# A change to a kernel

A Trainium2 kernel in Tile for eight cores. Each change is traced through the code before it is run; then its result is given, and at the end why.

## The inputs

From the reference program:

~~~python
D_MODEL = 1024
BATCH = 1
SEQ = 256
DEPTH = 2
CHUNK = 64
EPS = 1e-6
N_BRANCHES = 2
D_CONV = D_MODEL
CONV_KERNEL = 31
D_POOL = D_MODEL
POOL_WINDOWS = (2, 4, 8, 16)
N_POOL_GROUPS = len(POOL_WINDOWS)
POOL_GROUP = D_POOL // N_POOL_GROUPS
D_IN = 2 * D_CONV + D_POOL + N_BRANCHES * D_MODEL
N_MOD = 6
PEER_HEADS = 8
PEER_NKEYS = 128
PEER_EXPERTS = PEER_NKEYS * PEER_NKEYS
PEER_DKEY = 256
PEER_DHALF = PEER_DKEY // 2
PEER_TOPK = 16
PEER_BLOCK = 128
kernel_name = "hybrid_gated_conv_pool_peer_encoder"
_drawn_inputs = setup_float32
def setup_float32(seed: int = 0) -> dict:
    key = jax.random.key(0)
    ks = jax.random.split(key, 24)
    f32 = jnp.float32
    L, D = DEPTH, D_MODEL
    nrm = lambda k, shape, s: jax.random.normal(k, shape, f32) * s
    return {
        "x": nrm(ks[0], (BATCH, SEQ, D), 1.0),
        "c": nrm(ks[1], (BATCH, D), 1.0),
        "ada_w": nrm(ks[2], (L, D, N_MOD * D), 0.5 * D ** -0.5),
        "ada_b": nrm(ks[3], (L, N_MOD * D), 0.02),
        "norm1_g": 1.0 + nrm(ks[4], (L, D), 0.05),
        "w_in": nrm(ks[5], (L, D, D_IN), D ** -0.5),
        "b_in": nrm(ks[6], (L, D_IN), 0.02),
        "conv_w": nrm(ks[7], (L, CONV_KERNEL, D_CONV), CONV_KERNEL ** -0.5),
        "conv_b": nrm(ks[8], (L, D_CONV), 0.02),
        "conv_ln_g": 1.0 + nrm(ks[9], (L, D_CONV), 0.05),
        "conv_ln_b": nrm(ks[10], (L, D_CONV), 0.02),
        "w_conv_out": nrm(ks[11], (L, D_CONV, D), D_CONV ** -0.5),
        "pool_w": nrm(ks[12], (L, N_POOL_GROUPS, POOL_GROUP, POOL_GROUP), POOL_GROUP ** -0.5),
        "pool_scale": 0.5 + nrm(ks[13], (L, D_POOL), 0.1),
        "w_out": nrm(ks[14], (L, D, D), D ** -0.5),
        "b_out": nrm(ks[15], (L, D), 0.02),
        "norm2_g": 1.0 + nrm(ks[16], (L, D), 0.05),
        "peer_wq": nrm(ks[17], (L, D, PEER_HEADS * PEER_DKEY), D ** -0.5),
        "peer_keys": nrm(ks[18], (L, PEER_HEADS, 2, PEER_NKEYS, PEER_DHALF), PEER_DHALF ** -0.5),
        "peer_u": nrm(ks[19], (L, PEER_EXPERTS, D), D ** -0.5),
        "peer_v": nrm(ks[20], (L, PEER_EXPERTS, D), 1.0),
        "final_g": 1.0 + nrm(ks[21], (D,), 0.05),
    }
def setup_float32(seed=0):
    import zlib
    import numpy as np
    out = dict(_drawn_inputs(seed))
    spreads = {}
    factors = {'b_in': 3.423, 'conv_b': 2.781, 'conv_ln_b': 3.377}
    for name, (base, spread) in spreads.items():
        noise = np.random.default_rng([zlib.crc32(name.encode()), seed]).standard_normal(out[name].shape)
        drawn = base * np.exp(spread * noise) if base else spread * noise
        out[name] = __import__('jax').numpy.asarray(drawn.astype(out[name].dtype))
    for name, factor in factors.items():
        out[name] = (out[name] * factor).astype(out[name].dtype)
    return out
def setup_inputs():
    return {k: jnp.asarray(v).astype(jnp.bfloat16) for k, v in setup_float32(0).items()}
~~~

## The kernel

This version passes the check below. Parts that the changes do not touch are left out, as marked.

~~~python
import numpy as np
import ml_dtypes
from concourse import mybir
import concourse.bass as bass
BF = mybir.dt.bfloat16
F32 = mybir.dt.float32
H16 = mybir.dt.float16
I32 = mybir.dt.int32
A = mybir.AluOpType
F = mybir.ActivationFunctionType
X = mybir.AxisListType.X
RG = [list(range(8))]
# ... lines 13 to 43 left out
def kernel(tc, ins, outs):
    nc = tc.nc
    ins = {k: v[tuple(slice(None) for _ in v.shape)] for k, v in ins.items()}
# ... lines 47 to 49 left out
    oh_d = nc.inline_tensor(np.eye(8, dtype=np.float32), name="onehots")
# ... lines 51 to 69 left out
    with ExitStack() as es:
        cp = es.enter_context(tc.sbuf_pool(name="const", bufs=1))
        wp = es.enter_context(tc.sbuf_pool(name="w", bufs=1))
# ... lines 73 to 75 left out
        def ps(tag, shape, dt=F32, bufs=2):
            return pp.tile(shape, dt, name=tag, tag=tag, bufs=bufs)
# ... lines 78 to 81 left out
        def after(name):
            later(lambda: gate_by.append(marks[name]), name)
# ... lines 84 to 103 left out
        def load_ada(l, hs=(0, 1, 2)):
            if "ada" not in W[l]:
                W[l]["ada"] = wp.tile([128, 6144], BF, name=f"ada{l}", tag="ada")
            for h in hs:
                q = slice(2048 * h, 2048 * h + 2048)
                ld(W[l]["ada"][:, q], ins["ada_w"][l][:, q], 512 * KB)
        def load_win(l, ns=(0, 1, 2, 3)):
            if "win" not in W[l]:
                W[l]["win"] = wp.tile([128, 4, 8, 128], BF, name=f"win{l}", tag="win")
# ... lines 113 to 119 left out
        def load_wpp(l):
            src = ins["w_in"][l].rearrange("(k p) (j q) -> p k j q", p=128, q=1024)
            t = wp.tile([128, 8, 256], BF, name=f"wpp{l}", tag="wn", bufs=2)
            ld(t[:], src[:, :, 2, bass.ds((pid // 2) * 256, 256)], 512 * KB)
            W[l]["wpp"] = t
            t = wp.tile([128, 2, 128], BF, name=f"plw{l}", tag="plw", bufs=1)
            ld(t[:], ins["pool_w"][l, 0].rearrange("(h p) q -> p h q", p=128), 64 * KB)
            W[l]["plw"] = t
        def load_sq(l, nm, key):
            t = wp.tile([128, 8, 128], BF, name=f"{nm}{l}", tag=nm, bufs=1)
# ... lines 130 to 133 left out
        def load_wq(l):
            t = wp.tile([128, 8, 256], BF, name=f"wq{l}", tag="wn", bufs=2)
            ld(t[:], ins["peer_wq"][l].rearrange("(k p) q -> p k q", p=128), 512 * KB)
            W[l]["wq"] = t
            t = wp.tile([128, 2, 128], BF, name=f"keys{l}", tag="keys", bufs=1)
            ld(t[:], ins["peer_keys"][l, 0].rearrange("s n k -> n s k"), 64 * KB)
            W[l]["keys"] = t
        def load_u(l, i):
            t = wp.tile([128, 1024], BF, name=f"un{l}_{i}", tag="un", bufs=6)
            ld(t[:], ins["peer_u"][l, i * 128 : (i + 1) * 128, :], 256 * KB)
            W[l].setdefault("un", []).append(t)
        def load_v(l, i):
            t = wp.tile([128, 1024], BF, name=f"v{l}_{i}", tag="v", bufs=16)
            ld(t[:], ins["peer_v"][l, i * 128 : (i + 1) * 128, :], 256 * KB)
            W[l].setdefault("v", []).append(t)
        spq = []
        def later(fn, *need):
            spq.append((fn, need))
# ... lines 152 to 168 left out
        def table(f):
            S.activation(dmy[:], dmy[:], f)
# ... lines 171 to 177 left out
        table(F.Sigmoid)
        xnat = []
        for b in range(2):
            t = wp.tile([128, 1024], BF, name=f"xnat{b}", tag="v", bufs=16)
            ld(t[:], ins["x"][0, b * 128 : (b + 1) * 128, :], 256 * KB)
            xnat.append(t)
        pid = nc.sync.partition_id()
        load_win(0, (0, 1))
        for l in range(2):
            rowload(
                "b", "b_in", ins["b_in"][l].rearrange("(j q) -> j q", q=1024)[:, bass.ds(pid * 128, 128)], 5, q=dma
            )
        load_wpp(0)
        load_win(0, (2, 3))
        lim[0] = 1024 * KB
        blob_t = cp.tile([128, blob.shape[1]], I32, name="blob")
        load_ada(0, (1, 2))
        oh = cp.tile([128, 8], F32, name="oh")
        xin = cp.tile([128, 2, 128], BF, name="xin")
        dma(xin[:], ins["x"][0].rearrange("(b p) d -> p b d", p=128)[:, :, bass.ds(pid * 128, 128)])
        dma(oh[:], oh_d[bass.ds(pid, 1), :].broadcast_to([128, 8]))
        load_wq(0)
        ld(blob_t[:], blob_d[:], 400 * KB)
        for i in range(4):
            load_u(0, i)
        lim[0] = 1024 * KB
        band = cp.tile([128, 2, 256], BF, name="band")
        ld(band[:], band_d[bass.ds(pid // 2, 1)].rearrange("o (h p) t -> p (o h) t", p=128), 128 * KB)
        load_sq(0, "wco", "w_conv_out")
        load_u(0, 4)
        load_u(0, 5)
        load_sq(0, "wo", "w_out")
        for i in range(6, 10):
            later(lambda i=i: load_u(0, i), f"u0_{i - 6}")
        later(lambda: load_ada(1), "mod0")
        later(lambda: load_win(1, (0, 1)), "z0")
        for i in (10, 11):
            later(lambda i=i: load_u(0, i), f"u0_{i - 6}")
        after("pl00")
        later(lambda: lim.__setitem__(0, 768 * KB))
        for i in range(12, 16):
            later(lambda i=i: load_u(0, i), f"u0_{i - 6}")
        for i in range(8):
# ... lines 221 to 229 stand in the diff
            for f in fns:
                later(f)
            for i in vs:
                later(lambda i=i: load_v(1, i), "v0_1")
            for i in us:
                later(lambda i=i: load_u(1, i), f"u0_{i + 10}" if i < 6 else f"u1_{i - 6}")
        later_l1("g01", (0, 1), ())
        later_l1("ob00", (2, 3), ())
# ... lines 238 to 250 stand in the diff
        iot = blob_t[:, 0:256]
        cmpt = blob_t[:, 256:512].bitcast(BF)
        iob = blob_t[:, 512:576].bitcast(BF)
        iota8 = cp.tile([128, 128, 8], BF, name="iota8")
        codes = blob_t[:, 576 : 576 + NCELL]
        def tile_i(shape, dt, name, tag=None, bufs=1):
            return ip.tile(shape, dt, name=name, tag=tag or name, bufs=bufs)
        class Chan:
            def __init__(self, l):
                R = self.R = {}
                p = "r_"
                if l == 0:
                    xa = tile_i([128, 2, 8, 128], H16, "xga")
                    self.xga = xa
                    R["sga0"] = tile_i([128, 8, 1], F32, "sga0")
                    R["sga1"] = tile_i([128, 8, 1], F32, "sga1")
                else:
                    xo = tile_i([128, 2, 8, 128], BF, "xo", "x0")
                    R["sgf0"] = tile_i([128, 8, 1], F32, "sgf0")
                    R["sgf1"] = tile_i([128, 8, 1], F32, "sgf1")
                if l == 0:
                    R["s4"] = tile_i([128, 8, 4], F32, f"s4g{l}", "s4g")
                    R["s4n"] = tile_i([128, 8, 2], F32, "s4n")
                    R["sgb"] = tile_i([128, 8, 2], F32, f"sgb{l}", "sgb")
                    for n in ("sv", "y", "xgb"):
                        R[n] = tile_i([128, 8, 256], H16, f"{n}g{l}", f"{n}g")
                else:
                    R["s41"] = tile_i([128, 8, 2], F32, f"s4g{l}", "s4g")
                    for b in range(2):
                        R[f"sgb{b}"] = tile_i([128, 8, 1], F32, f"sgb{l}{b}")
                    for n in ("sv", "y", "xgb"):
                        R[n] = tile_i([128, 2, 8, 128], H16, f"{n}g{l}", f"{n}g")
                for b in range(2):
                    R[f"pr{b}"] = tile_i([16, 3, 8, 16], F32, f"pr{l}{b}", f"pr{b}")
                    R[f"gr{b}"] = tile_i([128, 8, 256], H16, f"gr{l}{b}", f"gr{b}")
                    R[f"or{b}"] = tile_i([128, 8, 128], H16, f"or{l}{b}", f"or{b}")
                names = list(R)
                aps = {n: R[n][:] for n in names if l == 0 or n not in ("sv", "y", "xgb")}
                if l:
                    for n in ("sv", "y", "xgb"):
                        for b in range(2):
                            aps[f"{n}{b}"] = R[n][:, b]
# ... lines 293 to 296 left out
                if l == 0:
                    for n, r, w in (("mga", "gr1", 16), ("mgb", "gr0", 32), ("mgc", "sv", 48)):
# ... lines 299 to 327 left out
        S.activation(csg[:], cin[:], F.Sigmoid)
# ... lines 329 to 337 left out
        def diag(l, js, eng="v"):
            if "dg" not in W[l]:
                W[l]["dg"] = wp.tile([128, 31, 128], BF, name=f"dg{l}", tag="dg", bufs=1)
            for j in js:
# ... lines 342 to 344 left out
                else:
                    S.activation(o, idb[:], F.Copy, scale=c)
# ... lines 347 to 356 left out
        def rowbc2(rt, tag="sm"):
# ... lines 358 to 366 left out
        def evac(eng, out, in_):
            return S.activation(out, in_, F.Copy) if eng == "a" else V.tensor_copy(out, in_)
        def mod_send(l, a, b, name):
            ada = W[l]["ada"]
            mp = ps("sm", [128, 48])
            for i in range(a, b):
                T.matmul(mp[:, i - a : i - a + 1], ada[:, i * 128 : (i + 1) * 128], cact[:], start=True, stop=True)
# ... lines 374 to 411 left out
        def bias_z(l, ns=(0, 1, 2, 3)):
            d = W[l]
            bp = ps("sm", [128, 4])
            if "bz" not in d:
                d["bz"] = tile_i([128, 4], F32, f"bz{l}")
            w, o = ro["b_in"]
            for n in ns:
                for k in range(8):
                    T.matmul(bp[:, n : n + 1], d["win"][:, n, k, :], d["sh1"][:, k : k + 1], start=(k == 0), stop=(k == 7))
            for n in ns:
                c = o + 5 * l + (1, 0, 3, 4)[n]
                V.tensor_add(d["bz"][:, n : n + 1], bp[:, n : n + 1], colb[:, c : c + 1])
# ... lines 424 to 428 left out
        def pool_t(l, e0="a", e1="a"):
            d = W[l]
            d["wpt"] = wp.tile([128, 2, 1024], BF, name=f"wpt{l}", tag="wpt", bufs=1)
            for h, e in ((0, e0), (1, e1)):
                tr8(lambda k: d["wpp"][:, k, h * 128 : (h + 1) * 128], e, d["wpt"][:, h, :])
        def pool_w(l, engs="aa"):
            d = W[l]
            d["wpool"] = wp.tile([128, 8, 128], H16, name=f"wpoolh{l}", tag="wpool", bufs=1)
# ... lines 437 to 451 left out
        def keys_t(l, e0="a", e1="v"):
            d = W[l]
            d["wqt"] = wp.tile([128, 2, 1024], BF, name=f"wqt{l}", tag="wpt", bufs=1)
            for h, e in ((0, e0), (1, e1)):
                tr8(lambda k: d["wq"][:, k, h * 128 : (h + 1) * 128], e, d["wqt"][:, h, :])
            kp = ps("sm", [128, 256], BF)
            for h in range(2):
                T.transpose(kp[:, h * 128 : (h + 1) * 128], d["keys"][:, h, :], idb[:])
            d["kt"] = wp.tile([128, 2, 128], BF, name=f"kt{l}", tag="kt", bufs=1)
            evac(e1, d["kt"][:].rearrange("p h n -> p (h n)"), kp[:])
        def keys_w(l, qs):
            d = W[l]
            if "wka" not in d:
                d["wka"] = wp.tile([128, 8, 256], H16, name=f"wka{l}", tag="wka", bufs=1)
            for q in qs:
                mpp = ps("tr", [128, 2, 256])
                for kk in range(2):
                    k = 2 * q + kk
                    for h in range(2):
                        T.matmul(
                            mpp[:, kk, h * 128 : (h + 1) * 128],
                            d["wqt"][:, h, k * 128 : (k + 1) * 128],
                            d["kt"][:, h, :],
                            start=True,
                            stop=True,
                        )
                k = 2 * q
                if q % 2:
                    V.tensor_tensor(
                        d["wka"][:, k : k + 2, :],
                        mpp[:],
                        d["A2"][:, k : k + 2].unsqueeze(2).broadcast_to([128, 2, 256]),
                        A.mult,
                    )
                else:
                    for kk in range(2):
                        S.activation(d["wka"][:, k + kk, :], mpp[:, kk], F.Copy, scale=d["A2"][:, k + kk : k + kk + 1])
        def keys_b(l):
            d = W[l]
            qp = ps("sm", [128, 2])
# ... lines 492 to 502 left out
            bp = ps("sm", [128, 256])
# ... lines 504 to 512 left out
            S.activation(d["bs"][:], bp[:], F.Copy)
# ... lines 514 to 516 left out
        def U(n, engs="av"):
            for j in range(n):
                l, i = uq_.pop(0)
                t = wp.tile([128, 8, 128], BF, name=f"ut{l}_{i}", tag="ut", bufs=16)
                un = W[l]["un"][i]
                tr8(lambda k: un[:, k * 128 : (k + 1) * 128], engs[j % len(engs)], t[:].rearrange("p k e -> p (k e)"))
                W[l].setdefault("ut", []).append(t)
                done.add(f"u{l}_{i}")
                pump()
        xr = tile_i([128, 256], F32, "xr")
        def sumsq(bs, n, x=xr):
            sq = tile_i([128, 256], BF, f"sq{n}", "sq", 2)
            st = tile_i([128, 2], F32, f"st{n}", "st", 2)
            sp = ps("sm", [128, 2])
            lo, hi = bs[0] * 128, bs[-1] * 128 + 128
            S.activation(sq[:, lo:hi], x[:, lo:hi], F.Square)
# ... lines 533 to 536 left out
        FILL = {}
        def fill(key):
            for f in FILL.get(key, ()):
# ... lines 540 to 575 left out
        def row_rms(l, rt, lo, hi):
            d = front(l)
            rb_p = ps("sm", [128, 256])
            for b in range(lo // 128, hi // 128):
                rowbc(rb_p[:, b * 128 : (b + 1) * 128], rt[:, b : b + 1])
            S.activation(d["rb"][:, lo:hi], rb_p[:, lo:hi], F.Copy)
# ... lines 582 to 584 left out
        def zsig(l, n, lo, hi):
            d = W[l]
            S.activation(d["sg"][:, max(n - 1, 0), lo:hi], d["zz"][:, n, lo:hi], F.Sigmoid, bias=d["bz"][:, n : n + 1])
# ... lines 588 to 597 left out
        def conv_mm(l, lo, hi, js):
            d = W[l]
            if 0 in js:
                d[f"cv{lo}"] = ps("sm", [128, 256])
# ... lines 602 to 604 left out
        def conv_out(l, lo, hi):
# ... lines 606 to 608 left out
            S.activation(d["uq"][:, lo:hi], cv[:, lo:hi], F.Square, bias=col("cb", l))
        def mixer(l, rt, zv, zlo):
# ... lines 611 to 613 left out
            if l == 0:
                cb_p = ps("sm", [128, 128], BF)
                T.transpose(cb_p[:], rb_[:], idb[:])
                V.tensor_copy(colb[:], cb_p[:])
                bias_z(0, (0, 1))
                diag(0, range(9, 13))
            row_rms(l, rt, zlo, 256)
            for n in (2, 3):
                dst[n] = ps("mm", [128, 256])
# ... lines 623 to 632 left out
            sp = ps("sm", [128, 4])
# ... lines 634 to 639 left out
            if l == 0:
                bias_z(0, (2, 3))
# ... lines 642 to 649 left out
            mu = rowbc2(ms, "mm")
# ... lines 651 to 656 left out
            rsb = rowbc2(rs, "mm")
# ... lines 658 to 662 left out
            S.activation(nsg[:], nn[:], F.Sigmoid, bias=col("lb", l), scale=col("lg", l))
# ... lines 664 to 670 left out
            for b in range(2):
                zq = ps("mm", [128, 128])
# ... lines 673 to 676 left out
                S.activation(pt[:, b, :], zq[:], F.Copy, scale=rt[:, b : b + 1])
            fill((l, "sv2"))
            po = ps("mm", [128, 256])
# ... lines 680 to 684 left out
            cp_ = ps("mm", [128, 256])
            for k in range(8):
                T.matmul(cp_[:], d["wco"][:, k, :], svg[:, k, :], start=(k == 0), stop=(k == 7))
            warm(3, l)
            y = tile_i([128, 256], H16, f"y{l}", "nf")
            V.tensor_mul(y[:], cp_[:], sg[:, 1, :])
# ... lines 691 to 696 left out
            op = ps("mm", [128, 256])
# ... lines 698 to 707 left out
            table(F.Gelu)
# ... lines 709 to 726 left out
        def conv_mm_h(l, b, js):
            d = W[l]
            if 0 in js:
                d[f"cv{b}"] = ps("sm", [128, 128])
            for j in js:
                T.matmul(
                    d[f"cv{b}"][:], d["dg"][:, j, :], d["up"][:, b * 128 + j : b * 128 + 128 + j], start=(j == 0), stop=(j == 30)
                )
# ... lines 735 to 738 left out
        def stats(l, b, name):
            d, h = W[l], half(b)
            sp = ps("sm", [128, 2])
# ... lines 742 to 746 left out
        def z23(l, lo, hi):
            d = W[l]
            t = ps("mm", [128, 2, hi - lo])
            for n in (2, 3):
                for k in range(8):
                    T.matmul(t[:, n - 2, :], d["win"][:, n, k, :], d["hA"][:, k, lo:hi], start=(k == 0), stop=(k == 7))
            V.tensor_tensor(
                d["zz"][:, 2:4, lo:hi], t[:], d["rb"][:, lo:hi].unsqueeze(1).broadcast_to([128, 2, hi - lo]), A.mult
            )
            for n in (2, 3):
                zsig(l, n, lo, hi)
        def ln_a(l, b):
            d, h = W[l], half(b)
            ms = tile_i([128, 2], F32, f"ms{l}{b}")
            V.tensor_reduce(ms[:], d[f"s4g{b}"].rearrange("p r b -> p b r"), axis=X, op=A.add)
            mu = ps("mm", [128, 128])
            rowbc(mu[:], ms[:, 0:1])
            vr = tile_i([128, 1], F32, f"vr{l}{b}")
            V.tensor_mul(vr[:], ms[:, 0:1], ms[:, 0:1])
            V.tensor_sub(vr[:], ms[:, 1:2], vr[:])
            rs = tile_i([128, 1], F32, f"rs{l}{b}")
            rms(rs[:], vr[:])
            V.tensor_sub(d["cen"][:, h], d["uc"][:, h], mu[:])
            d[f"rs{b}"] = rs
        def ln_b(l, b):
            d, h = W[l], half(b)
            rsb = ps("mm", [128, 128])
            rowbc(rsb[:], d[f"rs{b}"][:])
            nn, nf, nsg, sv = (d[n][:, h] for n in ("nn", "nf", "nsg", "sv"))
            V.tensor_mul(nn, d["cen"][:, h], rsb[:])
            S.activation(nsg, nn, F.Sigmoid, bias=col("lb", l), scale=col("lg", l))
            V.tensor_scalar(nf, nn, col("lg", l), col("lb", l), A.mult, A.add)
            mark(f"sv{l}{b}", V.tensor_mul(sv, nf, nsg))
            d[f"svg{b}"] = ch.gather(f"sv{b}", sv)
        def pool(l, b, rt):
            d, h = W[l], half(b)
            zq = ps("mm", [128, 128])
            for k in range(8):
                T.matmul(zq[:], d["hA"][:, k, h], d["wpool"][:, k, :], start=(k == 0), stop=(k == 7))
            S.activation(d["pt"][:, b, :], zq[:], F.Copy, scale=rt[:, b : b + 1])
        def pool_out(l, b):
            d, h = W[l], half(b)
            po = ps("mm", [128, 128])
# ... lines 790 to 798 stand in the diff
            mark(f"y{l}{b}", V.tensor_add(d["yb"][:, h], d["y"][:, h], d["yp"][:, h]))
            d[f"yg{b}"] = ch.gather(f"y{b}", d["yb"][:, h])
            V.tensor_scalar(d["xa"][:, h], xr[:, h], d["gb"][:], None, A.add)
        def dpart(l, b):
            d, h = W[l], half(b)
            op = ps("mm", [128, 128])
            for k in range(8):
                T.matmul(op[:], d["wo"][:, k, :], d[f"yg{b}"][:, k, :], start=(k == 0), stop=(k == 7))
            mark(f"xb{l}{b}", V.scalar_tensor_tensor(d["xb"][:, h], op[:], d["g1"][:], d["xa"][:, h], A.mult, A.add))
            d[f"xgb{b}"] = ch.gather(f"xgb{b}", d["xb"][:, h])
            st = sumsq((b,), f"b{l}{b}", d["xb"])
            d[f"sgb{b}"] = ch.gather(f"sgb{b}", st)
            V.scalar_tensor_tensor(xr[:, h], op[:], d["g1"][:], d["xa"][:, h], A.mult, A.add)
        def topk_keys(l, b, s, between=None):
            sf = s[:].rearrange("p h n -> p (h n)")
            V.scalar_tensor_tensor(sf.bitcast(I32), sf.bitcast(I32), -128, iot, A.bitwise_and, A.bitwise_or)
            t16 = tile_i([128, 2, 16], F32, f"t16{l}{b}", "t16", 2)
            s2 = tile_i([128, 2, 128], F32, f"s2{l}{b}", "f1", 2)
            for h in range(2):
                V.max(t16[:, h, 0:8], s[:, h, :])
            if between:
                between()
            for h in range(2):
                V.match_replace(s2[:, h, :], t16[:, h, 0:8], s[:, h, :], -3e38)
            for h in range(2):
                V.max(t16[:, h, 8:16], s2[:, h, :])
            return t16
        def topk_pairs(l, b, t16):
            cd = tile_i([128, NCELL], F32, f"cd{l}{b}", "cd")
            o = 0
            for a0, a1, nb in CELLS:
                na = a1 - a0
                V.tensor_tensor(
                    cd[:, o : o + na * nb].rearrange("p (a b) -> p a b", b=nb),
                    t16[:, 0, a0:a1].unsqueeze(2).broadcast_to([128, na, nb]),
                    t16[:, 1, 0:nb].unsqueeze(1).broadcast_to([128, na, nb]),
                    A.add,
                )
                o += na * nb
            ci = cd[:].bitcast(I32)
            V.scalar_tensor_tensor(ci, ci, -256, codes, A.bitwise_and, A.bitwise_or)
            c16 = tile_i([128, 16], F32, f"c16{l}{b}", "c16", 2)
# ... lines 841 to 873 left out
        def topk_send(l, b, plex):
            pl, ex = plex
            rz = tile_i([128, 1], F32, f"rz{l}{b}", "rz", 2)
            V.tensor_reduce(rz[:], ex[:], axis=X, op=A.add)
            V.reciprocal(rz[:], rz[:])
            i = V.tensor_scalar(pl[:, 2, :], ex[:], rz[:], None, A.mult)
            mark(f"pl{l}{b}", i)
            return ch.a2a(f"pr{b}", pl[:], "R (S q) j k -> S q j R k")
        def oh_views(oog):
            return [oog[:, j].rearrange("p a c -> p (a c)").rearrange("p (n q) -> p n q", q=16) for j in range(3)]
        def keys_in(l, b, pr):
            kp = ps("sm", [128, 3, 16])
            for j in range(3):
                T.transpose(kp[:, j, :], pr[:, j].rearrange("q r k -> q (r k)"), idf[:16, :16])
            ks = tile_i([128, 3, 16], H16, f"ks{l}{b}", "ks", 2)
            V.tensor_copy(ks[:], kp[:])
            W[l][f"ks{b}"] = ks
        def onehots(l, b, pr, oog, js, hs_=(0, 1)):
            if f"ks{b}" not in W[l]:
                keys_in(l, b, pr)
            ks = W[l][f"ks{b}"]
            o = oh_views(oog)
            for h in hs_:
                hs = slice(8 * h, 8 * h + 8)
                for j in js:
                    V.tensor_tensor(
                        o[j][:, :, hs],
                        iota8[:],
                        ks[:, j, hs].unsqueeze(1).broadcast_to([128, 128, 8]),
                        A.is_equal,
                    )
                V.tensor_tensor(o[0][:, :, hs], o[0][:, :, hs], ks[:, 2, hs].unsqueeze(1).broadcast_to([128, 128, 8]), A.mult)
        def g_mm(l, b, oog, engs="avav", ws=range(4)):
            o1, o2, gs = oh_views(oog)
            for w in ws:
                gp = ps("tr", [128, 4, 128])
                for q in range(4):
                    T.matmul(gp[:, q, :], o2[:, :, 4 * w + q], o1[:, :, 4 * w + q], start=True, stop=True)
                i = evac(engs[w], gs[:, :, 4 * w : 4 * w + 4].rearrange("p i q -> p q i"), gp[:])
            if 3 in ws:
                mark(f"g{l}{b}", i)
                return ch.a2a(f"gr{b}", gs.rearrange("p (s i) q -> p s (i q)", s=8), "R p S f -> S p R f")
# ... lines 916 to 930 left out
        def out_send(l, b, banks):
            ob = tile_i([128, 8, 128], H16, f"ob{l}{b}", "ob")
            obf = ob[:].rearrange("p s f -> p (s f)")
            if b:
                S.activation(obf[:, 0:512], banks[0], F.Copy)
            else:
                V.tensor_copy(obf[:, 0:512], banks[0])
            mark(f"ob{l}{b}", S.activation(obf[:, 512:1024], banks[1], F.Copy))
            return ch.a2a(f"or{b}", ob[:], "R p S f -> S p R f")
        def out_sum(l, b, orr):
            xs = ps("sm", [128, 128])
# ... lines 942 to 945 left out
        def peer0(l):
# ... lines 947 to 961 left out
            sp0, sp1 = ps("sm", [128, 256])[:], ps("tr", [128, 256])[:]
# ... lines 963 to 965 left out
            S.activation(rb[:], rb_p[:], F.Copy)
# ... lines 967 to 975 left out
            for k in range(8):
                S.activation(
                    h2[:, k, :], h2[:, k, :], F.Identity, scale=d["A2"][:, k : k + 1], bias=d["sh2"][:, k : k + 1]
# ... lines 979 to 982 left out
            first = [ps("mm", [128, 256])[:], ps("mm", [128, 256])[:], vq[:, 0:256], vq[:, 512:768]]
            for k in range(8):
                if k == 4:
                    fill((l, "u1"))
                for e in range(4):
                    T.matmul(first[e], d["ut"][e][:, k, :], h2[:, k, :], start=(k == 0), stop=(k == 7))
            for e in range(4):
                S.activation(act[:, e, :], first[e], F.Gelu)
            def u_mm(i, mid=None):
                ap = ps("mm", [128, 2, 256])
                for e in range(2):
                    if e and mid:
                        mid()
                    for k in range(8):
                        T.matmul(ap[:, e, :], d["ut"][2 * i + e][:, k, :], h2[:, k, :], start=(k == 0), stop=(k == 7))
                S.activation(act[:, 2 * i : 2 * i + 2, :], ap[:], F.Gelu)
            oog = wp.tile([128, 3, 16, 128], H16, name=f"oog{l}", tag="ada")
            t0 = topk_keys(l, 0, s0)
            p0 = topk_pairs(l, 0, t0)
            s1 = score_out(1, sp1)
            res = {}
            def send0():
                res["pr0"] = topk_send(l, 0, p0)
            t1 = topk_keys(l, 1, s1, send0)
            pr0 = res["pr0"]
            diag(1, range(14), "g")
            kin, gat = 3, 5
            def half0():
                keys_in(l, 0, pr0)
                onehots(l, 0, pr0, oog, (1, 0))
                res["p1"] = topk_pairs(l, 1, t1)
            for i in range(2, 8):
# ... lines 1015 to 1017 left out
                if i == gat:
                    u_mm(i, lambda: g_mm(l, 0, oog, "aaaa", (0, 1)))
                    pr1 = topk_send(l, 1, res["p1"])
                    diag(1, range(14, 31))
                    gr0 = g_mm(l, 0, oog, "aaaa", (2, 3))
                elif i == 6:
                    u_mm(i, lambda: keys_in(l, 1, pr1))
                else:
                    u_mm(i)
            return oog, act, gr0, pr1
        def peer1(l, c1, d1):
# ... lines 1029 to 1033 left out
            def start(b):
# ... lines 1035 to 1037 left out
                rms(rt[:, b : b + 1], ss[:])
                sp = ps("tr", [128, 256])
                for k in range(8):
                    T.matmul(sp[:], xg[:, k, :], d["wka"][:, k, :], start=(k == 0), stop=(k == 7))
                rb_p = ps("sm", [128, 128])
                rowbc(rb_p[:], rt[:, b : b + 1])
                S.activation(rb[:, h], rb_p[:], F.Copy)
                s = tile_i([128, 2, 128], F32, f"s{l}{b}", "s", 2)
                V.scalar_tensor_tensor(
                    s[:].rearrange("p h n -> p (h n)"), sp[:], rt[:, b : b + 1], d["bs"][:], A.mult, A.add
                )
                for k in (0, 2):
                    V.tensor_tensor(
                        h2[:, k : k + 2, h], xg[:, k : k + 2, :], rb[:, h].unsqueeze(1).broadcast_to([128, 2, 128]), A.mult
                    )
                for k in range(4, 8):
                    G.tensor_tensor(h2[:, k, h], xg[:, k, :], rb[:, h], A.mult)
                for k in range(8):
                    a2, sh = d["A2"][:, k : k + 1], d["sh2"][:, k : k + 1]
                    if k % 2:
                        V.tensor_scalar(h2[:, k, h], h2[:, k, h], a2, sh, A.mult, A.add)
                    else:
                        S.activation(h2[:, k, h], h2[:, k, h], F.Identity, scale=a2, bias=sh)
                return s
            def u_mm(b, c, mid=None):
                ap = ps("mm", [128, 4, 128])
                for e in range(4):
                    if e == 2 and mid:
                        mid()
                    for k in range(8):
                        T.matmul(ap[:, e, :], d["ut"][4 * c + e][:, k, :], h2[:, k, half(b)], start=(k == 0), stop=(k == 7))
                S.activation(act[:, 4 * c : 4 * c + 4, half(b)], ap[:], F.Gelu)
            s0 = start(0)
            c1()
            fill((l, "u0"))
            vq = ps("vo", [128, 1024], bufs=1)
            first = [ps("mm", [128, 128])[:], ps("mm", [128, 128])[:], vq[:, 0:128], vq[:, 512:640]]
            for k in range(8):
                if k == 4:
                    fill((l, "u1"))
                for e in range(4):
                    T.matmul(first[e], d["ut"][e][:, k, :], h2[:, k, 0:128], start=(k == 0), stop=(k == 7))
# ... lines 1080 to 1109 stand in the diff
            oog, act, gr0, pr1 = front
            fill((l, "g"))
            onehots(l, 1, pr1, oog, (1, 0), (0,))
            gate(act, 0, gr0, (0, 1))
            onehots(l, 1, pr1, oog, (1, 0), (1,))
            gate(act, 0, gr0, (2, 3))
            vo = ps("vo", [128, 1024], bufs=1)
            bk0 = [vo[:, 0:512], vo[:, 512:1024]]
            def v0(*rng):
                v_mm(l, act, 0, bk0, range(*rng))
            def v1(*rng):
                v_mm(l, act, 1, bk1, range(*rng))
            v0(2)
            for w in range(4):
                v0(2 + w, 3 + w)
                gr1 = g_mm(l, 1, oog, "aaaa", (w,))
            if l == 0:
                mod_first(1)
                mod_rest(1)
                v0(6, 8)
                pool_t(1, "a", "v")
                v0(8, 10)
# ... lines 1132 to 1157 stand in the diff
                v1(8, 11)
                tail(0)
                v1(11, 13)
            for n in range(2):
                v_mm(l, act, 1, bk1, range(13, 16), (n,))
            done.add(f"v{l}_1")
            pump()
            if l:
                table(F.Sigmoid)
            or1 = out_send(l, 1, bk1)
            fill((l, "or"))
            out_sum(l, 1, or1)
            fill((l, "os"))
            tail(1)
        mod_send(0, 0, 16, "mga")
        cols_p = ps("sm", [128, 128], BF)
        T.transpose(cols_p[:], ra[:], idb[:])
        V.tensor_copy(cols[:], cols_p[:])
        V.tensor_copy(idf, idb[:])
        diag(0, range(5))
        diag(0, range(24, 31), "g")
        ssx = tile_i([128, 2], F32, "ssx")
        sqx = tile_i([128, 1024], BF, "sqx", "zz")
        mod_first(0)
        for b in range(2):
            tr8(lambda k: xnat[b][:, k * 128 : (k + 1) * 128], "va"[b], x0[:, b].rearrange("p k t -> p (k t)"))
        for b in range(2):
            S.activation(sqx[:], xnat[b][:], F.Square, scale=1.0 / 32, accum_out=ssx[:, b : b + 1])
        wt = ps("vo", [128, 1024], bufs=1)
        for _ in range(3):
            T.matmul(wt[:, 0:512], idb[:], xnat[0][:, 0:512], start=True, stop=True)
        rt0 = tile_i([128, 2], F32, "rt0")
        W[0]["hA"] = tile_i([128, 8, 256], H16, "hA0", "hA")
        for k in range(8):
            o, i = W[0]["hA"][:, k, :].rearrange("p (b t) -> p b t", b=2), x0[:, :, k, :]
            V.tensor_scalar(o, i, W[0]["A1"][:, k : k + 1], None, A.mult)
        diag(0, range(5, 9))
        rms(rt0[:], ssx[:])
        diag(0, range(20, 24), "a")
        def residual():
            x_p = ps("tr", [128, 256], BF)
            for b in range(2):
                T.transpose(x_p[:, b * 128 : (b + 1) * 128], xin[:, b, :], idb[:])
            V.tensor_copy(xr[:], x_p[:])
        FILL[(0, "preconv")] = [lambda: diag(0, range(15, 20)), lambda: pool_t(0, "a", "v")]
        FILL[(0, "ln")] = [lambda: mod_send(0, 16, 48, "mgb")]
        FILL[(0, "rs")] = [lambda: pool_w(0)]
        FILL[(0, "sv")] = [residual, lambda: mod_rest(0), lambda: U(1, "a")]
        FILL[(0, "sv2")] = [lambda: keys_t(0, "a", "v")]
        FILL[(0, "sv3")] = [lambda: U(1, "v")]
        FILL[(0, "y")] = [lambda: keys_w(0, range(4)), lambda: U(1, "a")]
        FILL[(0, "xb")] = [lambda: keys_b(0), lambda: U(2, "a"), lambda: warm(1, 0)]
# ... lines 1210 to 1212 left out
        FILL[(0, "u1")] = [lambda: U(1, "a")]
        FILL[(0, "u2")] = [lambda: U(2, "a")]
        FILL[(0, "u3")] = [lambda: U(2, "a"), lambda: mod_send(1, 0, 48, "mgc")]
        FILL[(0, "u4")] = [lambda: U(2, "a")]
        FILL[(0, "u5")] = [lambda: U(2, "a")]
        FILL[(0, "u6")] = [lambda: U(2, "a")]
# ... lines 1219 to 1224 left out
            V.tensor_copy(xb[:], xr[:, bsl])
            st = sumsq((b,), f"a{b}")
            st_a[b] = ch.gather(f"sga{b}", st)
            ch.gather(f"xga{b}", xb[:])
            if b == 0:
                rt_half(0)
                scale_x(1, lambda b: xga[:, b], (0,))
        xga = ch.xga
        ssa = tile_i([128, 2], F32, "ssa")
        def rt_half(b):
            V.tensor_reduce(ssa[:, b : b + 1], st_a[b].rearrange("p r b -> p b r"), axis=X, op=A.add)
            rms(rta[:, b : b + 1], ssa[:, b : b + 1])
        def front_z():
            zn["zv"] = ps("vo", [128, 1024], bufs=1)
            zn["dst"] = {0: zn["zv"][:, 0:256], 1: zn["zv"][:, 512:768]}
            z_mm(1, zn["dst"], (0, 1), 0, 128)
            row_rms(1, rta, 0, 128)
            glu_h(1, zn["dst"], (0,))
        def front_conv():
            conv_mm_h(1, 0, range(31))
            conv_out_h(1, 0)
            z23(1, 0, 128)
        FILL[(0, "or")] = [front_conv]
        FILL[(0, "os")] = [lambda: stats(1, 0, "s4n")]
        second(0, peer0(0), tail0)
        ch.close()
        ch = Chan(1)
        pool(1, 0, rta)
        pool_out(1, 0)
        ln_a(1, 0)
        for k in range(8):
            o, i, a1 = W[1]["hA"][:, k, 128:256], xga[:, 1, k, :], W[1]["A1"][:, k : k + 1]
            if k % 2:
                S.activation(o, i, F.Copy, scale=a1)
            else:
                V.tensor_scalar(o, i, a1, None, A.mult)
            if k == 2:
                rt_half(1)
        U(1, "a")
        ln_b(1, 0)
        z_mm(1, zn["dst"], (0, 1), 128, 256)
# ... lines 1266 to 1287 stand in the diff
        FILL[(1, "u5")] = [lambda: U(1, "a")]
        FILL[(1, "u6")] = [lambda: U(1, "a")]
        def tail1(b):
            bsl = slice(b * 128, (b + 1) * 128)
            xf = tile_i([128, 128], BF, f"xf{b}", "xf", 2)
            V.tensor_scalar(xf[:], xr[:, bsl], col("fg", 0), None, A.mult)
            st = sumsq((b,), f"f{b}")
            tp = ps("sm", [128, 128], BF)
            T.transpose(tp[:], xf[:], idb[:])
            xt = tile_i([128, 128], BF, f"xt{b}", "xt", 2)
            V.tensor_copy(xt[:], tp[:])
            sg = ch.gather(f"sgf{b}", st)
            xo = ch.gather(f"xo{b}", xt[:])
            st_a[b] = (xo, sg)
            if b:
                finish(1)
        def finish(b):
            xo, sg = st_a[b]
            ss = tile_i([128, 1], F32, f"ssf{b}")
            V.tensor_reduce(ss[:], sg.rearrange("p r b -> p b r"), axis=X, op=A.add)
            rt = tile_i([128, 1], F32, f"rtf{b}")
            rms(rt[:], ss[:])
            yo = tile_i([128, 1024], BF, f"yo{b}", "or0" if b else "sgm")
            xof = xo.rearrange("p r d -> p (r d)")
            V.tensor_scalar(yo[:, 0:768], xof[:, 0:768], rt[:], None, A.mult)
# ... lines 1313 to 1317 stand in the diff
~~~

## The check

Each version is built for the chip and then run in the instruction-level simulator with its race detector on. The run must end, and the outputs must be finite and agree with the reference within bounds. A version can fail by a data race, a semaphore race, a deadlock, NaN or inf, wrong values, a read of memory that it has not written, or a refusal by the build. The simulator fills memory that was never written with NaN and refuses most reads of bytes that still belong to an earlier tile. Tile gives a tile its slot at its first write; tiles of one tag take their slots in the order in which the code first writes them, while other ready work may be reordered; a deadlock over slots is found when the kernel is built.

## Change 1, to the kernel above

~~~diff
--- before.py
+++ after.py
@@ -221,9 +221,11 @@
             later(lambda i=i: load_v(0, i))
         later(lambda: load_wpp(1), "pool0")
         later(lambda: load_wq(1), "keys0")
-        for i in range(8, 16):
+        for i in range(8, 12):
             later(lambda i=i: load_v(0, i))
         later(lambda: load_win(1, (2, 3)))
+        for i in range(12, 16):
+            later(lambda i=i: load_v(0, i))
         later(lambda: lim.__setitem__(0, 512 * KB))
         def later_l1(name, us, vs, *fns):
             after(name)
@@ -238,13 +240,12 @@
         later_l1("sta0", (4,), ())
         later_l1("ob01", (5,), (), lambda: load_sq(1, "wco", "w_conv_out"))
         later_l1("sta1", (6,), (), lambda: load_sq(1, "wo", "w_out"))
-        later_l1("sv10", (7, 8), (0,))
-        later_l1("y10", (), (1, 2))
-        later_l1("s411", (9,), (3,))
-        later_l1("stb10", (10,), (4,))
-        later_l1("sv11", (11,), (5,))
-        later_l1("y11", (), (6, 7))
-        later_l1("stb11", (12, 13, 14, 15), (8,))
+        later_l1("sv10", (7,), (0,))
+        later_l1("y10", (8,), ())
+        later_l1("stb10", (9, 10), (1,))
+        later_l1("sv11", (11,), (2,))
+        later_l1("y11", (), (3, 4))
+        later_l1("stb11", (12, 13, 14, 15), (5, 6, 7, 8))
         later_l1("pl10", (), range(9, 16))
         idf_t = cp.tile([128, 128], F32, name="idf")
         idf = idf_t[:]
@@ -790,9 +791,9 @@
             for q in range(b + 1):
                 T.matmul(po[:], d["pt"][:, q, :], band[:, q, h], start=(q == 0), stop=(q == b))
             V.scalar_tensor_tensor(d["yp"][:, h], po[:], col("psc", l), d["sg"][:, 2, h], A.mult, A.mult)
-        def cpart(l, b):
+        def cpart(l, b, tag="mm"):
             d, h = W[l], half(b)
-            cp_ = ps("mm", [128, 128])
+            cp_ = ps(tag, [128, 128])
             for k in range(8):
                 T.matmul(cp_[:], d["wco"][:, k, :], d[f"svg{b}"][:, k, :], start=(k == 0), stop=(k == 7))
             V.tensor_mul(d["y"][:, h], cp_[:], d["sg"][:, 1, h])
@@ -1080,30 +1081,28 @@
             for e in range(4):
                 S.activation(act[:, e, 0:128], first[e], F.Gelu)
             t0 = topk_keys(l, 0, s0)
-            d1()
             p0 = topk_pairs(l, 0, t0)
             fill((l, "u2"))
             u_mm(0, 1)
+            d1()
+            pr0 = topk_send(l, 0, p0)
             fill((l, "u3"))
+            u_mm(0, 2)
             s1 = start(1)
-            u_mm(0, 2)
-            res = {}
-            def send0():
-                res["pr0"] = topk_send(l, 0, p0)
-            t1 = topk_keys(l, 1, s1, send0)
-            pr0 = res["pr0"]
+            t1 = topk_keys(l, 1, s1)
             fill((l, "u4"))
+            oog = wp.tile([128, 3, 16, 128], H16, name=f"oog{l}", tag="ada")
+            keys_in(l, 0, pr0)
+            onehots(l, 0, pr0, oog, (1, 0))
+            p1 = topk_pairs(l, 1, t1)
             u_mm(1, 0)
             fill((l, "u5"))
-            u_mm(1, 1, lambda: keys_in(l, 0, pr0))
-            oog = wp.tile([128, 3, 16, 128], H16, name=f"oog{l}", tag="ada")
-            onehots(l, 0, pr0, oog, (1, 0))
-            p1 = topk_pairs(l, 1, t1)
+            u_mm(1, 1)
             fill((l, "u6"))
-            u_mm(0, 3)
-            u_mm(1, 2, lambda: g_mm(l, 0, oog, "aaaa", (0, 1)))
+            u_mm(0, 3, lambda: g_mm(l, 0, oog, "aaaa", (0, 1)))
+            gr0 = g_mm(l, 0, oog, "aaaa", (2, 3))
+            u_mm(1, 2)
             pr1 = topk_send(l, 1, p1)
-            gr0 = g_mm(l, 0, oog, "aaaa", (2, 3))
             u_mm(1, 3, lambda: keys_in(l, 1, pr1))
             return oog, act, gr0, pr1
         def second(l, front, tail):
@@ -1132,26 +1131,27 @@
                 pool_w(1, "av")
                 v0(10, 12)
                 keys_t(1, "a", "a")
-                v0(12, 16)
+                v0(12, 14)
+                bias_z(1)
+                v0(14, 16)
             else:
                 v0(6, 16)
             gate(act, 1, gr1)
             or0 = out_send(l, 0, bk0)
             bk1 = [ps("mm", [128, 512])[:], ps("mm", [128, 512])[:]]
             if l == 0:
-                v1(4)
-                bias_z(1)
+                v1(2)
+                keys_w(1, range(2))
+                v1(2, 4)
+                keys_w(1, range(2, 4))
                 out_sum(l, 0, or0)
                 v1(4, 6)
                 tail(0)
-                v1(6, 8)
-                keys_w(1, range(2))
-                v1(8, 9)
-                keys_w(1, range(2, 4))
-                v1(9, 10)
+                v1(6, 7)
                 keys_b(1)
+                v1(7, 9)
                 front_z()
-                v1(10, 13)
+                v1(9, 13)
             else:
                 v1(8)
                 out_sum(l, 0, or0)
@@ -1266,22 +1266,21 @@
         row_rms(1, rta, 128, 256)
         glu_h(1, zn["dst"], (1,))
         z23(1, 128, 256)
-        conv_mm_h(1, 1, range(16))
         cpart(1, 0)
-        conv_mm_h(1, 1, range(16, 31))
+        conv_mm_h(1, 1, range(31))
         conv_out_h(1, 1)
         U(1, "a")
         stats(1, 1, "s41")
+        dpart(1, 0)
         pool(1, 1, rta)
+        U(2, "av")
+        ln_a(1, 1)
         U(1, "a")
-        dpart(1, 0)
-        U(1, "v")
-        ln_a(1, 1)
-        table(F.Gelu)
-        U(1, "a")
-        ln_b(1, 1)
-        pool_out(1, 1)
-        FILL[(1, "u1")] = [lambda: U(1, "a")]
+        def c1():
+            ln_b(1, 1)
+            pool_out(1, 1)
+            table(F.Gelu)
+        FILL[(1, "u1")] = [lambda: U(1, "a"), lambda: cpart(1, 1, "sm")]
         FILL[(1, "u2")] = [lambda: U(2, "a")]
         FILL[(1, "u3")] = [lambda: U(4, "aava")]
         FILL[(1, "u4")] = [lambda: U(2, "a")]
@@ -1313,5 +1312,5 @@
             S.activation(yo[:, 768:1024], xof[:, 768:1024], F.Copy, scale=rt[:])
             dma(outs[0][0, b * 128 : (b + 1) * 128, :], yo[:])
         FILL[(1, "or")] = [lambda: finish(0)]
-        second(1, peer1(1, lambda: cpart(1, 1), lambda: dpart(1, 1)), tail1)
+        second(1, peer1(1, c1, lambda: dpart(1, 1)), tail1)
         ch.close()
~~~

### Trace

1. The diff, hunk by hunk.
- Queued layer 0 loads: `load_win(1, (2, 3))` moves ahead of v12 to v15 (tags `win`, `v`).
- `later_l1`: the `s411` gate goes; un and v loads of layer 1 are spread differently (tags `un`, 6 slots, and `v`, 16 slots).
- `cpart`: new argument `tag` for its PSUM tile.
- `peer1`: d1, start(1), topk_send, keys_in, onehots, oog (tag `ada`) and g_mm change place.
- `second`, l == 0: `bias_z(1)`, `keys_w(1, ..)`, `keys_b(1)` and `front_z()` move among v0/v1 matmuls.
- Layer 1 body: convolution in one run; dpart(1,0), ln_a(1,1) and the U calls move; ln_b(1,1), pool_out(1,1) and the Gelu table go into `c1`; cpart(1,1,"sm") goes into FILL u1.
- The last hunk passes `c1`.

2. Is every load of layer 1 still issued, once and in index order? un: 0,1 / 2,3 / 4 / 5 / 6 / 7 / 8 / 9,10 / 11 / 12 to 15, so 16. v: 0 / 1 / 2 / 3,4 / 5 to 8 / 9 to 15, so 16, in order. The lists `W[1]["un"]` and `W[1]["v"]` are filled by append, so their indices match.

3. Does a U call ask for an un tile whose load still stands in the queue? `load_u(1, i)` for i >= 6 needs `u1_{i-6}`. U calls of layer 1: #0 before `ln_b(1, 0)`; #1 after `conv_out_h(1, 1)`; #2, #3 in `U(2, "av")`; #4; #5 in u1; #6, #7 in u2; #8 to #11 in u3; #12, #13 in u4; #14; #15. The total is 5+1+2+4+2+1+1 = 16, the same as before.

4. The queue taken in order, pumping only at the end of U, the slowest case. After #0: un6, since `sta1` comes from layer 0. After #1: `sv10` passed, v0, un7, `y10` passed because cpart(1,0) stands earlier. After #2: un8, then `stb10`, marked inside dpart(1,0), now before U(2), then v1. After #3: un9. After #4: un10. `sv11` is now marked in c1, so un11 comes after #5. `y11` is marked by cpart(1,1) after #5, so v3 and v4 come at #6. `stb11` comes from d1, which runs after `u_mm(0, 1)` and before u3.

5. Then #8 reads un8 (present), and its pump passes `stb11`, v5 to v8, un12, un13, un14. #9 adds un15; `pl10` was marked by `pr0 = topk_send(l, 0, p0)`, before u3, so v9 to v15 follow. #11 reads un11 (present); #12 reads un12 (present). The bodies of `pump`, `mark` and the sumsq mark are left out; names of the form `stb10` were already used by the passing queue. Slots: un12 takes un6's slot, whose reader is #6, already traced. The list index never runs past the loads.

6. Does each u_mm find its ut tiles? `first` reads ut 0 to 3 (made by #0 to #3). `u_mm(0, 1)` reads 4 to 7 after u2 (#7). `u_mm(0, 2)` reads 8 to 11 after u3 (#11). `u_mm(0, 3)` reads 12 to 15 after u6 (#15). For b = 1: chunks 0, 1, 2, 3 all come after start(1), which writes the second half of h2. All are covered, and all eight parts of act are written.

7. Producers of start(1): it reads layer 1's gathers `xgb1` and `sgb1`, written in `dpart(1, 1)`. d1 is called before u3, start(1) after `u_mm(0, 2)`. d1 in turn reads `d["yg1"]`, set by `cpart(1, 1, "sm")` in u1, at k == 4 of `first`. That reads `svg1` from ln_b(1,1), and `yp` from pool_out(1,1), both in `c1()`, which precedes `fill((l, "u0"))` and `first`. ln_b(1,1) reads `rs1` and `cen` from ln_a(1,1), which stands after `stats(1, 1, "s41")`; pool_out(1,1) reads `pt[:, 1]` from `pool(1, 1, rta)`. Each name exists before its read.

8. PSUM slots. Tags sm, tr and mm have two slots of one bank, vo one slot of two banks: 8 banks, as the PSUM page counts. `first` holds both mm slots while u1 is filled, so an mm tile in cpart there would wait for Gelus that come after the matmuls behind it. The call says "sm", so its bank is free of the open groups, and the u1 U uses tr. c1's `rsb` and `po` use mm before `first` opens. d1's `op` uses mm after `u_mm(0, 1)`, whose tile the Gelu frees.

9. Are the open accumulations disturbed? The Trainium skill's PSUM page says a `first_mm` clears bits over its whole bank and quadrants. The four groups of `first` lie in mm0, mm1, and columns 0 and 512 of vq, which are 2048 bytes apart: four banks. cpart's sm bank is a fifth. `u_mm(0, 3, lambda: g_mm(..))` and keys_in write tr and sm banks. No open group loses its bits.

10. `second`, l == 0. bk1 holds both mm slots from `bk1 =` to out_send(1). Between them: keys_w uses tr; out_sum, keys_b and the sumsq of tail use sm; `front_z` takes vo, free once `out_send(l, 0, bk0)` has read bk0, and row_rms takes sm. No mm tile appears until FILL `or`, after out_send(1). `bias_z(1)` uses sm, before bk1. The hole in tail0 is left out, and tail(0) already ran under bk1.

11. Ranges: v0 runs 0-2, four singles, 6-8, 8-10, 10-12, 12-14, 14-16; v1 runs 0-2, 2-4, 4-6, 6-7, 7-9, 9-13, then 13-16. Each tile is added once.

12. Does `bias_z(1)` read win columns 2 and 3 before their load is traced? The load stands behind `load_wq(1)` and four loads with no need of their own. `keys_t(1, "a", "a")` just before already reads `W[1]["wq"]`, so the queue had passed that point. `sh1` comes from `mod_first(1)`, earlier in the same branch.
keys_w(1) reads wqt, kt and A2, all made in the l == 0 branch before; wka's slot had its last layer 0 reader in peer0. keys_b still follows keys_w.

13. oog of layer 1 in tag `ada`: its first write is onehots, now after keys_in of pr0. Layer 0's oog was last read in second(0). onehots(0) writes parts 1 and 0; both g_mm halves read them before second() writes the b = 1 one-hots. The a2a that reads part 2 precedes its later overwriting by g_mm(1), so Tile holds that write.

14. topk: `cd` has one slot; p0 finishes with it before p1. t16 and s have two slots for two halves. pr0 is now sent before t1 is sought, so p0 lives shorter than before. `res` and `send0` of peer1 have no reader left.

15. The remaining question is the lifetime of cen, nn, nf, nsg, sv and pt past start(0), which writes h2 and rb. The tags of these tiles and of h2 stand in lines left out (1029-1033 and `front`). If one shared a slot, start(0) would wait for c1, which is traced behind it. No printed line shows such sharing, so nothing is built on it.

16. The Gelu table load in c1 follows the Sigmoid of ln_b; functions used after it are Copy, Square, Identity and Gelu. A load is placed before every activation that needs one anyway, as the ScalarE page says.

17. Weighing: no fault is found. The riskiest new access is `cpart(1, 1)` inside the open groups of `first`, closed by `ps(tag, [128, 128])` with "sm" and by c1's place ahead. The left-out tags keep a small chance of a slot deadlock. The forecast is a pass.

Verdict before the run: it passes the check (chance of passing: 77 in 100).

### Result

The version passed the check.

## Why change 1 passed

A near version deadlocked:

~~~text
concourse.bass_interp.DeadlockException: Deadlock detected!
Tile mm_2223 (needed by I-2224, InstMatmult from kernel.py::798) is waiting for a slot of tag 'mm' (without tag= or offset=, a tile's tag is its name) of pool 'ps' (bufs=2); all of that tag's slots are held by mm_2192, mm_2193.
If the tiles on a line above must be live at the same time, raise bufs= for their tag or give some of them another tag.
Core 0, ins I-2225, InstMatmult from kernel.py::798 deadlocked waiting for instruction I-2224, InstMatmult from kernel.py::798 to start in instruction I-2225
[cut]
~~~

From that version to this one:

~~~diff
--- before.py
+++ after.py
@@ -792,7 +792,7 @@
                 T.matmul(po[:], d["pt"][:, q, :], band[:, q, h], start=(q == 0), stop=(q == b))
             V.scalar_tensor_tensor(d["yp"][:, h], po[:], col("psc", l), d["sg"][:, 2, h], A.mult, A.mult)
-        def cpart(l, b):
+        def cpart(l, b, tag="mm"):
             d, h = W[l], half(b)
-            cp_ = ps("mm", [128, 128])
+            cp_ = ps(tag, [128, 128])
             for k in range(8):
                 T.matmul(cp_[:], d["wco"][:, k, :], d[f"svg{b}"][:, k, :], start=(k == 0), stop=(k == 7))
@@ -1281,5 +1281,5 @@
             pool_out(1, 1)
             table(F.Gelu)
-        FILL[(1, "u1")] = [lambda: U(1, "a"), lambda: cpart(1, 1)]
+        FILL[(1, "u1")] = [lambda: U(1, "a"), lambda: cpart(1, 1, "sm")]
         FILL[(1, "u2")] = [lambda: U(2, "a")]
         FILL[(1, "u3")] = [lambda: U(4, "aava")]
~~~

The easiest place to break is the new fill inside the first expert group of `peer1`. `first = [ps("mm", [128, 128])[:], ps("mm", [128, 128])[:], ...` takes both slots of tag `mm`. They are released only by `S.activation(act[:, e, 0:128], first[e], F.Gelu)`, after the loop over `k`. At `k == 4` the loop calls `fill((l, "u1"))`, which now contains a `cpart`.

The line that keeps it right is `lambda: cpart(1, 1, "sm")`, through `cp_ = ps(tag, [128, 128])`. It puts the accumulator in a tag with a slot free.

The near version called `cpart(1, 1)` with `ps("mm", ...)`. Its message says `mm_2223`, needed by I-2224 in `cpart`'s matmul, waits while `mm_2192` and `mm_2193` hold every slot; these are likely the two `first` tiles. Their Gelus need the matmuls of `k` 4 to 7, which are written behind `cpart` on the TensorE queue, so nothing can free a slot. I-2225 waits for I-2224 to start.

The rule is in the message: with `bufs=2`, tiles of one tag live together only up to two. In the earlier passing kernel the same `ps("mm", ...)` was safe because `cpart(1, 1)` ran as `c1()`, before `first` took its slots.

On a chip. No chip run of this version is shown, and a pass in the simulator leaves that open.

The trace in hindsight. The forecast was right, and step 8 decided it: `first` holds both `mm` slots while u1 is filled, and "sm" avoids the wait. That is the near version's cause.

Step 16 is false: "functions used after it are Copy, Square, Identity and Gelu" omits Sigmoid, which `if l: table(F.Sigmoid)` runs later.

Left-out lines carry "the u1 U uses tr" in step 8 (`tr8`), the absence of `mm` tiles in step 10 (`z_mm`, `glu_h`, part of `keys_b` and `tail0`), and the sources of `sh1` and `A2` and the layer 0 reads of `wka` in step 12. The queue order in steps 4, 5 and 12 assumes an unseen `pump`.

The pass settles step 15's doubt: unseen tags caused no slot deadlock.

To carry over. When a call that allocates a PSUM tile is moved into a fill inside an open accumulation loop, count the slots of its tag that the loop already holds, and check whether their release stands behind the moved call.
